# A change to a kernel

A Trainium2 kernel in Tile for eight cores. Each change is traced through the code before it is run; then its result is given, and at the end why.

## The reference

~~~python
import jax, jax.numpy as jnp
from jax import lax
import numpy as np
D_MODEL = 1024
BATCH = 1
SEQ = 512
DEPTH = 2
N_MIXERS = 2
CHUNK = 64
RMS_EPS = 1e-6
RWKV_HEAD = 64
RWKV_HEADS = D_MODEL // RWKV_HEAD
DECAY_LORA = max(32, int(round(1.8 * D_MODEL ** 0.5 / 32)) * 32)
A_LORA = max(32, int(round(1.8 * D_MODEL ** 0.5 / 32)) * 32)
GATE_LORA = max(32, int(round(0.6 * D_MODEL ** 0.8 / 32)) * 32)
GN_EPS = 64e-5
N_SHIFT_MIX = 6
SGU_BLOCK = 128
D_SGU = D_MODEL
SGU_GROUPS = 8
SGU_GROUP_DIM = D_SGU // SGU_GROUPS
LN_EPS = 1e-5
D_FF = -(-8 * D_MODEL // (3 * 256)) * 256
N_A = (DEPTH + 1) // N_MIXERS + (0 if N_MIXERS == 2 else 0)
N_B = DEPTH // N_MIXERS
kernel_name = "rwkv7_sgu_interleaved_sandwich_trunk"
def _rmsnorm(x, g):
    x32 = x.astype(jnp.float32)
    y = x32 * lax.rsqrt(jnp.mean(x32 * x32, axis=-1, keepdims=True) + RMS_EPS)
    return (y * g.astype(jnp.float32)).astype(x.dtype)
def _token_shift(x):
    return jnp.pad(x[:, :-1], ((0, 0), (1, 0), (0, 0)))
def _rwkv7_scan(r, w, k, v, a, b):
    B, T, H, N = r.shape
    def step(S, inp):
        r_t, w_t, k_t, v_t, a_t, b_t = inp
        sa = jnp.einsum('bhij,bhj->bhi', S, a_t)
        S = (S * w_t[:, :, None, :]
             + sa[..., None] * b_t[:, :, None, :]
             + v_t[..., None] * k_t[:, :, None, :])
        y = jnp.einsum('bhij,bhj->bhi', S, r_t)
        return S, y
    xs = tuple(jnp.moveaxis(t, 1, 0) for t in (r, w, k, v, a, b))
    S0 = jnp.zeros((B, H, N, N), jnp.float32)
    _, y = lax.scan(step, S0, xs)
    return jnp.moveaxis(y, 0, 1)
def _rwkv7_time_mix(x, mix, w_rkv, w0, w1, w2, a0, a1, a2, g1, g2,
                    k_k, k_a, r_k, gn_w, gn_b, w_o):
    B, T, D = x.shape
    H, N = RWKV_HEADS, RWKV_HEAD
    f32 = jnp.float32
    xx = _token_shift(x) - x
    xs = x[None] + xx[None] * mix[:, None, None, :]
    r, k, v = jnp.einsum('cbtd,cde->cbte', xs[:3], w_rkv)
    xw, xa, xg = xs[3], xs[4], xs[5]
    w_raw = (w0 + jnp.tanh(xw @ w1) @ w2).astype(f32)
    w_log = -jax.nn.softplus(-w_raw) - 0.5
    decay = jnp.exp(-jnp.exp(w_log))
    a = jax.nn.sigmoid(a0 + (xa @ a1) @ a2)
    g = jax.nn.sigmoid(xg @ g1) @ g2
    heads = lambda t: t.reshape(B, T, H, N).astype(f32)
    kk = heads(k * k_k)
    kk = kk / jnp.maximum(jnp.sqrt(jnp.sum(kk * kk, axis=-1, keepdims=True)), 1e-12)
    k = k * (1.0 + (a - 1.0) * k_a)
    r_h, k_h, v_h, a_h = heads(r), heads(k), heads(v), heads(a)
    y = _rwkv7_scan(r_h, decay.reshape(B, T, H, N), k_h, v_h, -kk, kk * a_h)
    mu = jnp.mean(y, axis=-1, keepdims=True)
    var = jnp.mean(jnp.square(y - mu), axis=-1, keepdims=True)
    y = (y - mu) * lax.rsqrt(var + GN_EPS)
    y = y * gn_w.reshape(H, N).astype(f32) + gn_b.reshape(H, N).astype(f32)
    y = y + jnp.sum(r_h * k_h * r_k.astype(f32), axis=-1, keepdims=True) * v_h
    y = y.reshape(B, T, D).astype(x.dtype)
    return (y * g) @ w_o
def _sgu_mixer(x, w_in, b_in, ln_w, ln_b, ws, bs, w_out):
    B, T, D = x.shape
    h = jax.nn.gelu(x @ w_in + b_in, approximate=False)
    u, v = jnp.split(h, 2, axis=-1)
    v32 = v.astype(jnp.float32)
    mu = jnp.mean(v32, axis=-1, keepdims=True)
    var = jnp.mean(jnp.square(v32 - mu), axis=-1, keepdims=True)
    v = ((v32 - mu) * lax.rsqrt(var + LN_EPS) * ln_w.astype(jnp.float32)
         + ln_b.astype(jnp.float32)).astype(x.dtype)
    n_blk = T // SGU_BLOCK
    vb = v.reshape(B, n_blk, SGU_BLOCK, SGU_GROUPS, SGU_GROUP_DIM)
    chunk_id = jnp.arange(SGU_BLOCK) // CHUNK
    mask = chunk_id[None, :] <= chunk_id[:, None]
    ws_m = jnp.where(mask[None], ws, jnp.zeros((), ws.dtype))
    s = jnp.einsum('gij,bnjgc->bnigc', ws_m, vb) + bs.T[None, None, :, :, None]
    s = s.reshape(B, T, D_SGU)
    return (u * s) @ w_out
def _swiglu(x, w_gate, w_up, w_down):
    return (jax.nn.silu(x @ w_gate) * (x @ w_up)) @ w_down
def setup_float32(seed: int = 0) -> dict:
    key = jax.random.key(0)
    ks = jax.random.split(key, 32)
    D = D_MODEL
    nrm = lambda k, shape, scale: jax.random.normal(k, shape, jnp.float32) * scale
    return {
        "x": nrm(ks[0], (BATCH, SEQ, D), 1.0),
        "norm_gains": 1.0 + nrm(ks[1], (DEPTH, 4, D), 0.1),
        "rwkv_mix": jax.random.uniform(ks[2], (N_A, N_SHIFT_MIX, D), jnp.float32),
        "rwkv_w_rkv": nrm(ks[3], (N_A, 3, D, D), D ** -0.5),
        "rwkv_w0": jax.random.uniform(ks[4], (N_A, D), jnp.float32, -6.5, -1.5),
        "rwkv_w1": nrm(ks[5], (N_A, D, DECAY_LORA), D ** -0.5),
        "rwkv_w2": nrm(ks[6], (N_A, DECAY_LORA, D), 0.5 * DECAY_LORA ** -0.5),
        "rwkv_a0": nrm(ks[7], (N_A, D), 0.1),
        "rwkv_a1": nrm(ks[8], (N_A, D, A_LORA), D ** -0.5),
        "rwkv_a2": nrm(ks[9], (N_A, A_LORA, D), 0.5 * A_LORA ** -0.5),
        "rwkv_g1": nrm(ks[10], (N_A, D, GATE_LORA), D ** -0.5),
        "rwkv_g2": nrm(ks[11], (N_A, GATE_LORA, D), GATE_LORA ** -0.5),
        "rwkv_k_k": 0.85 + nrm(ks[12], (N_A, D), 0.05),
        "rwkv_k_a": 1.0 + nrm(ks[13], (N_A, D), 0.05),
        "rwkv_r_k": -0.04 + nrm(ks[14], (N_A, RWKV_HEADS, RWKV_HEAD), 0.02),
        "rwkv_gn_w": 1.0 + nrm(ks[15], (N_A, D), 0.1),
        "rwkv_gn_b": nrm(ks[16], (N_A, D), 0.02),
        "rwkv_w_o": nrm(ks[17], (N_A, D, D), D ** -0.5),
        "sgu_w_in": nrm(ks[18], (N_B, D, 2 * D_SGU), D ** -0.5),
        "sgu_b_in": nrm(ks[19], (N_B, 2 * D_SGU), 0.02),
        "sgu_ln_w": 1.0 + nrm(ks[20], (N_B, D_SGU), 0.1),
        "sgu_ln_b": nrm(ks[21], (N_B, D_SGU), 0.02),
        "sgu_ws": nrm(ks[22], (N_B, SGU_GROUPS, SGU_BLOCK, SGU_BLOCK), SGU_BLOCK ** -0.5),
        "sgu_bs": 1.0 + nrm(ks[23], (N_B, SGU_GROUPS, SGU_BLOCK), 0.1),
        "sgu_w_out": nrm(ks[24], (N_B, D_SGU, D), D_SGU ** -0.5),
        "ffn_w_gate": nrm(ks[25], (DEPTH, D, D_FF), D ** -0.5),
        "ffn_w_up": nrm(ks[26], (DEPTH, D, D_FF), D ** -0.5),
        "ffn_w_down": nrm(ks[27], (DEPTH, D_FF, D), D_FF ** -0.5),
    }
def reference_float32(x, norm_gains,
              rwkv_mix, rwkv_w_rkv, rwkv_w0, rwkv_w1, rwkv_w2, rwkv_a0, rwkv_a1, rwkv_a2,
              rwkv_g1, rwkv_g2, rwkv_k_k, rwkv_k_a, rwkv_r_k, rwkv_gn_w, rwkv_gn_b, rwkv_w_o,
              sgu_w_in, sgu_b_in, sgu_ln_w, sgu_ln_b, sgu_ws, sgu_bs, sgu_w_out,
              ffn_w_gate, ffn_w_up, ffn_w_down):
    for i in range(DEPTH):
        j = i // N_MIXERS
        h = _rmsnorm(x, norm_gains[i, 0])
        if i % N_MIXERS == 0:
            h = _rwkv7_time_mix(h, rwkv_mix[j], rwkv_w_rkv[j], rwkv_w0[j], rwkv_w1[j],
                                rwkv_w2[j], rwkv_a0[j], rwkv_a1[j], rwkv_a2[j], rwkv_g1[j],
                                rwkv_g2[j], rwkv_k_k[j], rwkv_k_a[j], rwkv_r_k[j],
                                rwkv_gn_w[j], rwkv_gn_b[j], rwkv_w_o[j])
        else:
            h = _sgu_mixer(h, sgu_w_in[j], sgu_b_in[j], sgu_ln_w[j], sgu_ln_b[j],
                           sgu_ws[j], sgu_bs[j], sgu_w_out[j])
        x = x + _rmsnorm(h, norm_gains[i, 1])
        h = _rmsnorm(x, norm_gains[i, 2])
        h = _swiglu(h, ffn_w_gate[i], ffn_w_up[i], ffn_w_down[i])
        x = x + _rmsnorm(h, norm_gains[i, 3])
    return x
_drawn_inputs = setup_float32
def setup_float32(seed=0):
    import zlib
    import numpy as np
    out = dict(_drawn_inputs(seed))
    spreads = {}
    factors = {'rwkv_w1': 3.001,
     'rwkv_w2': 2.974,
     'rwkv_gn_b': 2.967,
     'sgu_b_in': 4.129,
     'sgu_ln_b': 7.808}
    for name, (base, spread) in spreads.items():
        noise = np.random.default_rng([zlib.crc32(name.encode()), seed]).standard_normal(out[name].shape)
        drawn = base * np.exp(spread * noise) if base else spread * noise
        out[name] = __import__('jax').numpy.asarray(drawn.astype(out[name].dtype))
    for name, factor in factors.items():
        out[name] = (out[name] * factor).astype(out[name].dtype)
    return out
def setup_inputs():
    return {k: jnp.asarray(v).astype(jnp.bfloat16) for k, v in setup_float32(0).items()}
def reference(**inputs):
    out = reference_float32(**{k: v.astype(jnp.float32) for k, v in inputs.items()})
    return jax.tree.map(lambda v: v.astype(jnp.bfloat16), out)
~~~

## The kernel

This version passes the check below. Parts that the changes do not touch are left out, as marked.

~~~python
import math
import ml_dtypes
import numpy as np
from concourse import mybir
import concourse.bass as bass
F32 = mybir.dt.float32
BF = mybir.dt.bfloat16
AF = mybir.ActivationFunctionType
OP = mybir.AluOpType
ALL = ("core_a", "core_b", "hbm")
GROUPS = [list(range(8))]
def input_shard_spec():
# ... lines 13 to 33 left out
def kernel(tc, ins, outs):
    nc = tc.nc
    out = outs[0]
    V, S, PE, PL, SP = nc.vector, nc.scalar, nc.tensor, nc.gpsimd, nc.sync
    LAM = math.exp(-0.5)
    from contextlib import ExitStack
    with tc.sbuf_pool(name="sb", bufs=1) as pool, tc.psum_pool(name="ps", bufs=8) as pp, ExitStack() as es:
# ... lines 41 to 43 left out
        def sb(shape, dt=BF, name=None, tag=None):
            cnt[0] += 1
            name = name or f"t{cnt[0]}"
            return cur[0].tile(shape, dt, name=name, tag=tag or name)
        def keep(shape, dt=BF, name=None):
            return pool.tile(shape, dt, name=name)
        def ps(shape=(128, 512), dt=F32):
            cnt[0] += 1
            return pp.tile(list(shape), dt, name=f"ps{cnt[0]}", tag="ps")
        LNE, SIG, SIL, GEL = "natural_log_exp_and_others", "sigmoid_and_others", "silu_and_others", "gelu_and_others"
        SETOF = {AF.Ln: LNE, AF.Exp: LNE, AF.Sigmoid: SIG, AF.Tanh: SIG, AF.Silu: SIL, AF.Gelu: GEL}
# ... lines 55 to 57 left out
        def table(name):
            p_ = S.preload_act_table_set(name)
            for q_ in tstate["last"] or []:
                nosync(p_, q_, "table order")
            tstate.update(set=name, last=[p_], pre=p_)
        def act(o, i, f, **kw):
            if f in SETOF and SETOF[f] != tstate["set"]:
                table(SETOF[f])
            r_ = S.activation(o, i, f, **kw)
            if f in SETOF:
                nosync(r_, tstate["pre"], "table set")
                tstate["last"].append(r_)
            return r_
        sched = {mybir.EngineType.PE, mybir.EngineType.Activation, mybir.EngineType.DVE, mybir.EngineType.Pool}
        with tc.manual_schedule(engines=sched):
            ones = keep([128, 128], name="ones")
            V.memset(ones[:], 1.0)
            ident = keep([128, 128], name="ident")
            PL.affine_select(ident[:], ones[:], pattern=[[1, 128]], compare_op=OP.is_equal, fill=0.0, base=0, channel_multiplier=-1)
            x_sb = sb([64, 1024], name="x_sb")
            SP.dma_start(x_sb[:], ins["x"][0])
# ... lines 79 to 81 left out
            table(LNE)
# ... lines 83 to 85 left out
            SP.dma_start(wl1[:], ins["rwkv_w1"][0].rearrange("(p k) e -> p k e", p=128))
            SP.dma_start(al1[:], ins["rwkv_a1"][0].rearrange("(p k) e -> p k e", p=128))
            SP.dma_start(gl1[:], ins["rwkv_g1"][0].rearrange("(p k) e -> p k e", p=128))
            wr = sb([128, 24, 128], name="wr")
            for c in (1, 2, 0):
                SP.dma_start(wr[:, c * 8:c * 8 + 8, :], ins["rwkv_w_rkv"][0, c].rearrange("(p k) e -> p k e", p=128))
            eps6 = keep([128, 1], F32, name="eps6")
# ... lines 93 to 100 left out
            ep = [sb([128, 4, 66], name=f"ep{g}") for g in range(2)]
            for g in range(2):
                V.memset(ep[g][:, :, 0:1], 1.0)
            zer = keep([128, 128], name="zer")
# ... lines 105 to 109 left out
            cen = sb([128, 128], name="cen")
            V.scalar_tensor_tensor(cen[:], blk[:], -1.0 / 64, ident[:], OP.mult, OP.add)
            nid = sb([128, 128], name="nid")
            V.tensor_scalar(nid[:], ident[:], -1.0, None, OP.mult)
# ... lines 114 to 118 left out
            epsl = keep([128, 1], F32, name="epsl")
            V.memset(epsl[:], 1e-5)
            kbias = sb([128, 1], F32, name="kbias")
            V.memset(kbias[:], 0.5 * 20 * math.log(2.0))
            tab = np.zeros((128, 10, 64), np.float32)
            t64 = np.arange(64)
            for li, b in enumerate([1, 2, 4, 8, 16, 32]):
                m_ = ((t64[:, None] // b) % 2 == 1) & (t64[None, :] // b == t64[:, None] // b - 1)
                tab[:, li, :] = np.tile(m_, (2, 1))
            tab[:, 0, :] *= -1.0
            tab[:, 6, :] = np.tile(tab[0:64, 0, :].T, (2, 1))
            tab[:, 7, :] = -np.tile(t64[:, None] < t64[None, :], (2, 1)).astype(np.float32)
            tab[:, 8, :] = np.tile(t64[:, None] <= t64[None, :], (2, 1))
            tab[:, 9, :] = np.tile(np.eye(64), (2, 1))
            tabd = nc.inline_tensor(np.ascontiguousarray(tab.reshape(128, 640).astype(ml_dtypes.bfloat16)))
            lvm = sb([128, 10, 64], name="lvm")
            SP.dma_start(lvm[:].rearrange("p a b -> p (a b)"), tabd[:])
            id64 = lvm[:, 9, :]
            for i, n in enumerate(["rwkv_w0", "rwkv_a0", "rwkv_k_k", "rwkv_k_a", "rwkv_gn_w", "rwkv_gn_b", "sgu_ln_w", "sgu_ln_b"]):
                SP.dma_start(vrow[i:i + 1, :], ins[n][:, :])
            SP.dma_start(vrow[8:9, :], ins["rwkv_r_k"].rearrange("o h n -> o (h n)"))
            wa2 = sb([128, 128], name="wa2")
            SP.dma_start(wa2[0:64, :], ins["rwkv_w2"][0])
            SP.dma_start(wa2[64:128, :], ins["rwkv_a2"][0])
            g2 = sb([128, 2, 128], name="g2")
            SP.dma_start(g2[:, 0, :], ins["rwkv_g2"][0, 0:128, :])
            SP.dma_start(g2[0:32, 1, :], ins["rwkv_g2"][0, 128:160, :])
# ... lines 146 to 151 stand in the diff
                sq = sb([128, 512])
                act(sq[:], z, AF.Square)
                return sq
            def rstd_of(sq):
                pm = ps([128, 64])
                for k in range(8):
                    PE.matmul(pm[:], lhsT=ones[:], rhs=sq[:, k * 64:(k + 1) * 64], start=(k == 0), stop=(k == 7))
                ln = sb([128, 64], F32)
                act(ln[:], pm[:], AF.Ln, bias=eps6[:], scale=1.0 / 1024)
                rs = sb([128, 64], F32)
                act(rs[:], ln[:], AF.Exp, scale=-0.5)
                return rs[:].unsqueeze(1).to_broadcast([128, 8, 64])
# ... lines 164 to 171 left out
            def postnorm(z, xT, i, n):
# ... lines 173 to 179 left out
                V.tensor_tensor(xn[:], t[:].rearrange("p k t -> p (k t)"), xT[:], OP.add)
                return xn
            def gather(dst, dst_all, src, pat):
                with tc.collective(replica_groups=GROUPS, shared_outs=[dst_all], sems=1) as cc:
                    (recv,) = cc.sems
                    inc = cc.remote_dma_broadcast_einops(dst, src, remote_sem=recv, repeat=pat)
                    cc.wait_inc(recv, inc, acquire=[dst_all])
            def a2a(dst, src, pat):
                with tc.collective(replica_groups=GROUPS, shared_outs=[dst], sems=1) as cc:
                    (recv,) = cc.sems
                    inc = cc.remote_dma_broadcast_einops(dst, src, remote_sem=recv, rearrange=pat)
                    cc.wait_inc(recv, inc, acquire=[dst])
            pc = ps([128, 8, 14], BF)
            for k in range(8):
                PE.transpose(pc[:, k, :], rows[:, k::8], ident[0:14, 0:14])
            px = ps([128, 512], BF)
            for k in range(8):
                PE.transpose(px[:, k * 64:(k + 1) * 64], x_sb[:, k::8], ident[0:64, 0:64])
            cols = keep([128, 8, 14], F32, name="cols")
            V.tensor_copy(cols[:], pc[:])
            def gain(i, n):
                return cols[:, :, i * 4 + n].unsqueeze(2).to_broadcast([128, 8, 64])
            mixB = sb([128, 6, 8, 64], name="mixB")
            for m in (1, 3, 4, 5, 0, 2):
                PL.tensor_copy(mixB[:, m], cols[:, :, 8 + m].unsqueeze(2).to_broadcast([128, 8, 64]))
            h0 = prenorm(px, 0, 0)
            table(SIG)
            def mix_of(eng, m):
                eng.tensor_tensor(um[m][:, :, 2:66], h0[:], mixB[:, m], OP.mult)
                eng.tensor_tensor(dm[m][:, :, 0:64], h0[:], um[m][:, :, 2:66], OP.subtract)
            xs, xa = {}, {}
            def xs_of(eng, m):
                mix_of(eng, m)
                xs[m] = sb([128, 8, 65], name=f"xs{m}")
                eng.tensor_tensor(xs[m][:], dm[m][:, :, 0:65], um[m][:, :, 1:66], OP.add)
                xa[m] = sb([128, 8, 8, 65], name=f"xa{m}")
            lh = sb([128, 3, 65], name="lh")
            lg = sb([128, 3, 8, 65], name="lg")
            V.memset(lh[:, 2, :], 0.0)
            xs_of(V, 1)
            for m in (3, 4, 5):
                mix_of(V, m)
            xs_of(V, 0)
# ... lines 223 to 228 stand in the diff
                    PE.matmul(pl[q:q + n, c, :], lhsT=wt[:, k, o:o + n], rhs=dm[m][:, k, 0:65], start=(k == 0), stop=False)
                    PE.matmul(pl[q:q + n, c, :], lhsT=wt[:, k, o:o + n], rhs=um[m][:, k, 1:66], start=False, stop=(k == 7))
            with tc.collective(replica_groups=GROUPS, shared_outs=[xa[1][:], lg[:], xa[0][:], xa[2][:]], sems=4) as cc:
                pend = []
                def send(dst, src, i, pat):
                    inc = cc.remote_dma_broadcast_einops(dst, src, remote_sem=cc.sems[i], repeat=pat)
                    pend.append((cc.sems[i], inc, dst))
                send(xa[1][:], xs[1][:], 0, "R p k t -> S p k R t")
                mix_of(PL, 2)
                PL.tensor_tensor(xs[2][:], dm[2][:, :, 0:65], um[2][:, :, 1:66], OP.add)
                act(lh[:, 0:2, :], pl[:, 0:2, :], AF.Copy)
                act(lh[0:32, 2, :], pl[0:32, 2, :], AF.Copy)
                send(lg[:], lh[:], 1, "R p c t -> S p c R t")
                send(xa[0][:], xs[0][:], 2, "R p k t -> S p k R t")
                send(xa[2][:], xs[2][:], 3, "R p k t -> S p k R t")
                for s_, inc, dst in pend:
                    cc.wait_inc(s_, inc, acquire=[dst])
            p = ps([128, 16], BF)
            PE.transpose(p[:], vrow[:], ident[0:16, 0:16])
            vc = keep([128, 16], F32, name="vc")
            act(vc[:], p[:], AF.Copy)
            w0, a0, k_k, k_a, gn_w, gn_b, ln_w, ln_b, r_k = [vc[:, i:i + 1] for i in range(9)]
            xT = keep([128, 512], F32, name="xT0")
            V.tensor_copy(xT[:], px[:])
            oka = sb([128, 1], F32, name="oka")
            V.tensor_scalar(oka[:], k_a, -1.0, 1.0, OP.mult, OP.add)
            blkrk = sb([128, 128], name="blkrk")
            V.tensor_scalar(blkrk[:], blk[:], r_k, None, OP.mult)
            def m3(m):
# ... lines 258 to 265 stand in the diff
                    PE.matmul(t[:], lhsT=wr[:, c * 8 + k, :], rhs=xa[c][:, k, 4 * g:4 * g + 4, 0:64], start=(k == 0), stop=(k == 7))
# ... lines 267 to 295 stand in the diff
                ssm[g] = sb([128, 256], F32)
# ... lines 297 to 310 stand in the diff
                rn[g] = sb([128, 256])
                act(rn[g][:], ssm[g][:], AF.Exp, scale=-0.5, bias=kbias[:])
                en[g] = sb([128, 256])
                act(en[g][:], cs[g][:], AF.Exp, scale=LAM)
                act(ep[g][:, :, 1:65], v3(cs[g][:]), AF.Exp, scale=-LAM)
                kk[g] = sb([128, 256])
                V.tensor_tensor(kk[g][:], kkr[g][:], rn[g][:], OP.mult)
                aen[g] = sb([128, 256])
                V.tensor_tensor(aen[g][:], ag[g][:], en[g][:], OP.mult)
                Bt[g] = sb([128, 4, 64])
# ... lines 321 to 498 stand in the diff
        def gate(t):
            PL.tensor_copy(t, lg[0:1, 0, 0, 0:1])
        gate(wo[0:1, 0, 0:1]); gate(wo[0:1, 2, 0:1]); gate(wo[0:1, 4, 0:1]); gate(wo[0:1, 6, 0:1])
        for i in range(1):
# ... lines 503 to 508 stand in the diff
            for wt, nm in ((wgt, "ffn_w_gate"), (wup, "ffn_w_up")):
                src = ins[nm][i].rearrange("(p k) e -> p k e", p=128)
                for q in range(2):
                    SP.dma_start(wt[i][:, 4 * q:4 * q + 4, :], src[:, 4 * q:4 * q + 4, :])
            d = ins["ffn_w_down"][i]
            SP.dma_start(wdn[i][:, 0:2, :], d[0:256, :].rearrange("(k p) e -> p k e", p=128))
            SP.dma_start(wdn[i][0:96, 2, :], d[256:352, :])
        load_ffn(0)
        wiu = keep([128, 8, 128], name="wiu")
        wiv = keep([128, 8, 128], name="wiv")
        gate(wiu[0:1, 0, 0:1]); gate(wiv[0:1, 0, 0:1])
        wiw = ins["sgu_w_in"][0].rearrange("(p k) e -> p k e", p=128)
        SP.dma_start(wiu[:], wiw[:, :, bass.ds(pid_s * 128, 128)])
        SP.dma_start(wiv[:], wiw[:, :, bass.ds(pid_s * 128 + 1024, 128)])
        bv = keep([1, 128], name="bv")
        SP.dma_start(bv[:], ins["sgu_b_in"][:, bass.ds(pid_s * 128 + 1024, 128)])
        ws_sb = keep([128, 128], name="ws_sb")
# ... lines 526 to 531 stand in the diff
        V.tensor_copy(bu[:], p[:])
        b_u = bu[:]
        wsT = keep([128, 128], name="wsT")
        p = ps([128, 128], BF)
        PE.transpose(p[:], ws_sb[:], ident[:])
        V.tensor_copy(wsT[:], p[:])
# ... lines 538 to 540 left out
        PE.matmul(prow[:], lhsT=ones[:, 0:1], rhs=wsT[:], start=True, stop=True)
        rsrow = keep([1, 128], name="rsrow")
        V.tensor_copy(rsrow[:], prow[:])
        lbrow = keep([1, 128], name="lbrow")
        SP.dma_start(lbrow[:], ins["sgu_ln_b"][:, :])
        PE.matmul(prs[:], lhsT=lbrow[:], rhs=rsrow[:], start=True, stop=False)
        PE.matmul(prs[:], lhsT=ones[0:1, :], rhs=bs_sb[:], start=False, stop=True)
        T2 = keep([128, 128], F32, name="T2")
# ... lines 549 to 561 stand in the diff
                for k in range(8):
                    PE.matmul(z[:, d * 64:(d + 1) * 64], lhsT=w[:, k, d::8], rhs=src[:, k, :], start=(k == 0), stop=(k == 7))
            return z
        def gather_h(h, nm):
            hgx = sb([128, 8, 512], name=nm, tag="hgx" if nm != "hs" else "hs")
            gather(hgx[:], hgx[:], h[:], "R p k t -> S p k (R t)")
            return hgx
        def ffn(i, xT):
# ... lines 570 to 575 stand in the diff
                for k in range(8):
                    PE.matmul(pg_[0:n, :], lhsT=wgt[i][:, k, o:o + n], rhs=hgx[:, k, :], start=(k == 0), stop=(k == 7))
                for k in range(8):
                    PE.matmul(pu_[0:n, :], lhsT=wup[i][:, k, o:o + n], rhs=hgx[:, k, :], start=(k == 0), stop=(k == 7))
                sl = sb([128, 512])
# ... lines 581 to 584 left out
            table(LNE)
            rec = []
            for hf in range(2):
                part = sb([128, 4, 512], name=f"part{i}_{hf}", tag=f"part{hf}")
                for d4 in range(4):
                    d = hf * 4 + d4
                    pd = ps()
                    for m, (ac, n) in enumerate(acts):
                        PE.matmul(pd[:], lhsT=wdn[i][0:n, m, d::8], rhs=ac[0:n, :], start=(m == 0), stop=(m == 2))
                    if d4 % 2 == 0:
                        V.tensor_copy(part[:, d4, :], pd[:])
                    else:
                        act(part[:, d4, :], pd[:], AF.Copy)
                rc = sb([128, 8, 4, 64], name=f"rec{i}_{hf}", tag=f"rec{hf}")
# ... lines 599 to 601 left out
            for hf in range(2):
                for r in range(8):
                    PE.matmul(z[:, hf * 256:(hf + 1) * 256], lhsT=ident[:], rhs=rec[hf][:, r].rearrange("p d t -> p (d t)"), start=(r == 0), stop=(r == 7))
# ... lines 605 to 609 left out
        table(GEL)
        hs_ = gather_h(h, "hs")
        pvt = [ps([128, 128]) for _ in range(4)]
        vg = sb([128, 4, 128], F32, name="vg")
        st = sb([128, 2, 4], F32, name="st")
        for t in range(4):
            for k in range(8):
                PE.matmul(pvt[t][:], lhsT=hs_[:, k, t * 128:(t + 1) * 128], rhs=wiv[:, k, :], start=(k == 0), stop=False)
            PE.matmul(pvt[t][:], lhsT=ones[0:1, :], rhs=bv[:], start=False, stop=True)
# ... lines 619 to 628 left out
        table(LNE)
        sm = sb([128, 8], F32)
        V.tensor_reduce(sm[:], stg[:].rearrange("p r e -> p e r"), mybir.AxisListType.X, OP.add)
# ... lines 632 to 639 left out
        act(rsl[:], var[:], AF.Exp, scale=-0.5)
# ... lines 641 to 646 left out
        V.scalar_tensor_tensor(sgt[:], psg[:], ln_w, T2[:].unsqueeze(1).to_broadcast([128, 4, 128]), OP.mult, OP.add)
# ... lines 648 to 651 left out
        z = out_proj(wout, ug2)
# ... lines 653 to 657 left out
        for k in range(8):
            PE.transpose(po[:, k * 128:(k + 1) * 128], xb[:, k * 64:(k + 1) * 64], ident[:])
# ... lines 660 to 663 left out
        SP.dma_start(out[0].rearrange("(r t) d -> t r d", t=64), og[:])
~~~

## The check

Each version is built for the chip and then run in the instruction-level simulator with its race detector on. The run must end, and the outputs must be finite and agree with the reference within bounds. A version can fail by a data race, a semaphore race, a deadlock, NaN or inf, wrong values, a read of memory that it has not written, or a refusal by the build. The simulator fills memory that was never written with NaN and refuses most reads of bytes that still belong to an earlier tile. Tile gives a tile its slot at its first write; tiles of one tag take their slots in the order in which the code first writes them, while other ready work may be reordered; a deadlock over slots is found when the kernel is built.

## Change 1, to the kernel above

~~~diff
--- before.py
+++ after.py
@@ -146,6 +146,12 @@
             pid_s = SP.partition_id()
             burow = keep([1, 128], name="burow")
             SP.dma_start(burow[:], ins["sgu_b_in"][:, bass.ds(pid_s * 128, 128)])
+            wz = sb([128, 512], name="wz")
+            PL.memset(wz[:], 0.0)
+            def warm(n):
+                pz_ = ps()
+                for _ in range(n):
+                    PE.matmul(pz_[:], lhsT=ones[:], rhs=wz[:], start=True, stop=True)
             def v3(ap):
                 return ap.rearrange("p (k t) -> p k t", t=64)
             def square_of(z):
@@ -223,6 +229,7 @@
             for m in (2,):
                 xs[m] = sb([128, 8, 65], name=f"xs{m}")
                 xa[m] = sb([128, 8, 8, 65], name=f"xa{m}")
+            warm(8)
             pl = ps([128, 3, 65])
             for wt, o, n, c, q, m in ((wl1, 0, 64, 0, 0, 3), (al1, 0, 64, 0, 64, 4), (gl1, 0, 128, 1, 0, 5), (gl1, 128, 32, 2, 0, 5)):
                 for k in range(8):
@@ -258,8 +265,8 @@
                 return m.unsqueeze(1).to_broadcast([128, 4, 64])
             HR = [slice(0, 64), slice(64, 128)]
             G2 = range(2)
-            def fix(t):
-                V.tensor_tensor(t[:, :, 1:8, 0], t[:, :, 1:8, 0], t[:, :, 0:7, 64], OP.add)
+            def fix(eng, t):
+                eng.tensor_tensor(t[:, :, 1:8, 0], t[:, :, 1:8, 0], t[:, :, 0:7, 64], OP.add)
             def proj(c, g):
                 t = ps([128, 256])
                 for k in range(8):
@@ -267,29 +274,34 @@
                 return t
             def f2(t):
                 return t.rearrange("p c t -> p (c t)")
-            pk, kkr, ksq = [None] * 2, [None] * 2, [None] * 2
-            fix(xa[1])
+            pk, kkr, ksq, ssm = ([None] * 2 for _ in range(4))
+            en, rn, kk, aen, At, Bt, ka, kp, Kt, rt, Rt, rk, pr, pv, vt = ([None] * 2 for _ in range(15))
+            sg = [sb([128, 256], F32) for g in G2]
+            ag = [sb([128, 256]) for g in G2]
+            cs = [sb([128, 256], F32) for g in G2]
+            def pairs(dst, lhs, rhs, start=True):
+                for c in range(4):
+                    for r in HR:
+                        PE.matmul(dst[r, c, :], lhsT=lhs(r, c), rhs=rhs(r, c), start=start, stop=True, skip_group_check=not start)
+            fix(V, xa[1])
             for g in G2:
                 pk[g] = proj(1, g)
+            fix(V, lg)
+            lw_ = sb([64, 8, 64], name="lw_")
+            act(lw_[:], lg[0:64, 0, :, 0:64], AF.Tanh)
+            for g in G2:
                 kkr[g] = sb([128, 256])
                 V.tensor_scalar(kkr[g][:], pk[g][:], k_k, None, OP.mult)
                 ksq[g] = sb([128, 256])
                 V.tensor_tensor(ksq[g][:], kkr[g][:], kkr[g][:], OP.mult)
-            fix(lg)
-            lw_ = sb([64, 8, 64], name="lw_")
-            act(lw_[:], lg[0:64, 0, :, 0:64], AF.Tanh)
             pw_, pa_ = ps(), ps()
             PE.matmul(pw_[:], lhsT=wa2[0:64, :], rhs=lw_[:], start=True, stop=True)
             PE.matmul(pa_[:], lhsT=wa2[64:128, :], rhs=lg[64:128, 0, :, 0:64], start=True, stop=True)
-            sg = [sb([128, 256], F32) for g in G2]
-            ag = [sb([128, 256]) for g in G2]
-            cs = [sb([128, 256], F32) for g in G2]
             for g in G2:
                 act(sg[g][:], pw_[:, g * 256:g * 256 + 256], AF.Sigmoid, bias=w0)
             for g in G2:
                 act(ag[g][:], pa_[:, g * 256:g * 256 + 256], AF.Sigmoid, bias=a0)
             table(LNE)
-            ssm = [None] * 2
             for g in G2:
                 pss = ps([128, 256])
                 PE.matmul(pss[:], lhsT=blk[:], rhs=ksq[g][:], start=True, stop=True)
@@ -297,14 +309,12 @@
                 V.tensor_scalar(ssm[g][:], pss[:], 1e-24, None, OP.max)
             for g in G2:
                 V.tensor_tensor_scan(cs[g][:], cmask[:], sg[g][:], 0.0, OP.mult, OP.add)
-            fix(xa[0])
-            en, rn, kk, aen, At, Bt, ka, kp, Kt, rt, Rt, rk = ([None] * 2 for _ in range(12))
-            pr = [None] * 2
             for g in G2:
                 ka[g] = sb([128, 256])
                 V.tensor_scalar(ka[g][:], ag[g][:], k_a, oka[:], OP.mult, OP.add)
                 kp[g] = sb([128, 256])
                 V.tensor_tensor(kp[g][:], pk[g][:], ka[g][:], OP.mult)
+            fix(PL, xa[0])
             for g in G2:
                 pr[g] = proj(0, g)
                 act(ssm[g][:], ssm[g][:], AF.Ln, scale=float(2 ** 20))
@@ -321,178 +331,189 @@
                 V.tensor_tensor(f2(Bt[g][:]), kk[g][:], aen[g][:], OP.mult)
                 At[g] = sb([128, 4, 64])
                 V.tensor_tensor(At[g][:], v3(kk[g][:]), ep[g][:, :, 0:64], OP.mult)
+            gh = sb([128, 2, 8, 64], name="gh")
             for g in G2:
                 rt[g] = sb([128, 256])
                 act(rt[g][:], pr[g][:], AF.Copy)
+            act(gh[:, 0], lg[:, 1, :, 0:64], AF.Sigmoid)
+            act(gh[0:32, 1], lg[0:32, 2, :, 0:64], AF.Sigmoid)
+            table(LNE)
             LT = [sb([128, 4, 64]) for g in G2]
-            X, XT, pX, pXT = ([None] * 2 for _ in range(4))
-            def pairs(dst, lhs, rhs, start=True):
-                for c in range(4):
-                    for r in HR:
-                        PE.matmul(dst[r, c, :], lhsT=lhs(r, c), rhs=rhs(r, c), start=start, stop=True, skip_group_check=not start)
-            for g in G2:
-                pL, pLT = ps([128, 4, 64]), ps([128, 4, 64])
-                pairs(pLT, lambda r, c: Bt[g][r, c, :], lambda r, c: At[g][r, c, :])
+            X, XT, pX, pXT, pLT, pz, Z = ([None] * 2 for _ in range(7))
+            dg, MT, QT, KD, VV, RA, RU, BD, PT = ([sb([128, 4, 64], name=f"{n}{g}") for g in G2]
+                                                  for n in ("dg", "MT", "QT", "KD", "VV", "RA", "RU", "BD", "PT"))
+            for g in G2:
+                pL, pLT[g] = ps([128, 4, 64]), ps([128, 4, 64])
+                pairs(pLT[g], lambda r, c: Bt[g][r, c, :], lambda r, c: At[g][r, c, :])
                 pairs(pL, lambda r, c: At[g][r, c, :], lambda r, c: Bt[g][r, c, :])
-                V.tensor_tensor(LT[g][:], pLT[:], m3(lvm[:, 7, :]), OP.mult)
+                V.tensor_tensor(LT[g][:], pLT[g][:], m3(lvm[:, 7, :]), OP.mult)
                 X[g] = sb([128, 4, 64], name=f"X0_{g}")
                 XT[g] = sb([128, 4, 64], name=f"XT0_{g}")
                 V.tensor_tensor(X[g][:], pL[:], m3(lvm[:, 0, :]), OP.mult)
-                V.tensor_tensor(XT[g][:], pLT[:], m3(lvm[:, 6, :]), OP.mult)
                 V.tensor_tensor(X[g][:], X[g][:], m3(id64), OP.add)
+                PL.tensor_tensor(dg[g][:], ep[g][:, :, 64:65].to_broadcast([128, 4, 64]), m3(id64), OP.mult)
+                V.tensor_tensor(XT[g][:], LT[g][:], m3(lvm[:, 6, :]), OP.mult)
                 V.tensor_tensor(XT[g][:], XT[g][:], m3(id64), OP.add)
-                pX[g], pXT[g] = ps([128, 4, 64]), ps([128, 4, 64])
-                PE.matmul(f2(pX[g][:]), lhsT=ident[:], rhs=f2(X[g][:]), start=True, stop=True, skip_group_check=True)
-                PE.matmul(f2(pXT[g][:]), lhsT=ident[:], rhs=f2(XT[g][:]), start=True, stop=True, skip_group_check=True)
-            def level(li, g):
-                pz = ps([128, 4, 64])
-                Z = sb([128, 4, 64], name=f"Z{li}_{g}")
-                Xo, XTo = X[g], XT[g]
-                pairs(pz, lambda r, c: LT[g][r, c, :], lambda r, c: Xo[r, c, :])
-                V.tensor_tensor(Z[:], pz[:], m3(lvm[:, li, :]), OP.mult)
-                if li < 5:
-                    pairs(pX[g], lambda r, c: XTo[r, c, :], lambda r, c: Z[r, c, :], start=False)
-                    X[g] = sb([128, 4, 64], name=f"X{li}_{g}")
-                    act(X[g][:], pX[g][:], AF.Copy)
-                pairs(pXT[g], lambda r, c: Z[r, c, :], lambda r, c: XTo[r, c, :], start=False)
-                XT[g] = sb([128, 4, 64], name=f"XT{li}_{g}")
-                act(XT[g][:], pXT[g][:], AF.Copy)
-            dg = [sb([128, 4, 64], name=f"dg{g}") for g in G2]
-            BP = [sb([128, 4, 2, 64], name=f"BP{g}") for g in G2]
-            RH = [sb([128, 4, 2, 64], name=f"RH{g}") for g in G2]
-            KD = [sb([128, 4, 64], name=f"KD{g}") for g in G2]
-            VV = [sb([128, 4, 64], name=f"VV{g}") for g in G2]
-            MT = [sb([128, 4, 64], name=f"MT{g}") for g in G2]
-            QT = [sb([128, 4, 64], name=f"QT{g}") for g in G2]
-            pv, vt = [None] * 2, [None] * 2
-            def fill0(g):
-                PL.tensor_tensor(dg[g][:], ep[g][:, :, 64:65].to_broadcast([128, 4, 64]), m3(id64), OP.mult)
+            fix(PL, xa[2])
+            def evac(dst, lhs, rhs, mask=None):
+                pt = ps([128, 4, 64])
+                pairs(pt, lhs, rhs)
+                if mask is None:
+                    act(dst[:], pt[:], AF.Copy)
+                else:
+                    V.tensor_tensor(dst[:], pt[:], m3(lvm[:, mask, :]), OP.mult)
+            def f_kr(g):
                 Kt[g] = sb([128, 4, 64])
                 V.tensor_tensor(f2(Kt[g][:]), kp[g][:], en[g][:], OP.mult)
                 Rt[g] = sb([128, 4, 64])
                 V.tensor_tensor(Rt[g][:], v3(rt[g][:]), ep[g][:, :, 1:65], OP.mult)
                 rk[g] = sb([128, 256])
                 PL.tensor_tensor(rk[g][:], rt[g][:], kp[g][:], OP.mult)
-                if g == 0:
-                    fix(xa[2])
+            def f_v(g):
                 pv[g] = proj(2, g)
                 vt[g] = sb([128, 4, 64])
                 act(f2(vt[g][:]), pv[g][:], AF.Copy)
-            def fill1(g):
-                pt = ps([128, 4, 64])
-                pairs(pt, lambda r, c: At[g][r, c, :], lambda r, c: nid[r, r])
-                act(RH[g][:, :, 0, :], pt[:], AF.Copy)
-                pm = ps([128, 4, 64])
-                pairs(pm, lambda r, c: Kt[g][r, c, :], lambda r, c: At[g][r, c, :])
-                V.tensor_tensor(MT[g][:], pm[:], m3(lvm[:, 7, :]), OP.mult)
-                pt = ps([128, 4, 64])
-                pairs(pt, lambda r, c: vt[g][r, c, :], lambda r, c: cen[r, r])
-                act(VV[g][:], pt[:], AF.Copy)
-            def fill2(g):
-                pt = ps([128, 4, 64])
-                pairs(pt, lambda r, c: Bt[g][r, c, :], lambda r, c: dg[g][r, c, :])
-                act(BP[g][:, :, 0, :], pt[:], AF.Copy)
-                pt = ps([128, 4, 64])
-                pairs(pt, lambda r, c: Bt[g][r, c, :], lambda r, c: Rt[g][r, c, :])
-                V.tensor_tensor(BP[g][:, :, 1, :], pt[:], m3(lvm[:, 8, :]), OP.mult)
-            def fill3(g):
-                pu = ps([128, 4, 64])
-                pairs(pu, lambda r, c: MT[g][r, c, :], lambda r, c: VV[g][r, c, :])
-                act(RH[g][:, :, 1, :], pu[:], AF.Copy)
-                pt = ps([128, 4, 64])
-                pairs(pt, lambda r, c: Kt[g][r, c, :], lambda r, c: dg[g][r, c, :])
-                act(KD[g][:], pt[:], AF.Copy)
-            def fill4(g):
-                pt = ps([128, 4, 64])
-                pairs(pt, lambda r, c: Kt[g][r, c, :], lambda r, c: Rt[g][r, c, :])
-                V.tensor_tensor(QT[g][:], pt[:], m3(lvm[:, 8, :]), OP.mult)
-            for li, fill in zip(range(1, 6), (fill0, fill1, fill2, fill3, fill4)):
+            def f_ra(g):
+                evac(RA[g], lambda r, c: At[g][r, c, :], lambda r, c: nid[r, r])
+            def f_mt(g):
+                evac(MT[g], lambda r, c: Kt[g][r, c, :], lambda r, c: At[g][r, c, :], 7)
+            def f_vv(g):
+                evac(VV[g], lambda r, c: vt[g][r, c, :], lambda r, c: cen[r, r])
+            def f_bd(g):
+                evac(BD[g], lambda r, c: Bt[g][r, c, :], lambda r, c: dg[g][r, c, :])
+            def f_kd(g):
+                evac(KD[g], lambda r, c: Kt[g][r, c, :], lambda r, c: dg[g][r, c, :])
+            def f_pt(g):
+                evac(PT[g], lambda r, c: Bt[g][r, c, :], lambda r, c: Rt[g][r, c, :], 8)
+            def f_qt(g):
+                evac(QT[g], lambda r, c: Kt[g][r, c, :], lambda r, c: Rt[g][r, c, :], 8)
+            def f_ru(g):
+                evac(RU[g], lambda r, c: MT[g][r, c, :], lambda r, c: VV[g][r, c, :])
+            gg = sb([128, 512])
+            gb = sb([128, 512])
+            gw = sb([128, 512])
+            def f_gg(g):
+                pg = ps([128, 256])
+                o = slice(g * 256, g * 256 + 256)
+                PE.matmul(pg[:], lhsT=g2[:, 0, :], rhs=gh[:, 0, 4 * g:4 * g + 4, :], start=True, stop=False)
+                PE.matmul(pg[:], lhsT=g2[0:32, 1, :], rhs=gh[0:32, 1, 4 * g:4 * g + 4, :], start=False, stop=True)
+                act(gg[:, o], pg[:], AF.Copy)
+            def f_gb(g):
+                pb = ps([128, 256])
+                o = slice(g * 256, g * 256 + 256)
+                PE.matmul(pb[:], lhsT=blkrk[:], rhs=rk[g][:], start=True, stop=True)
+                V.tensor_tensor(gb[:, o], pb[:], f2(vt[g][:]), OP.mult)
+                PL.tensor_scalar(gb[:, o], gb[:, o], gn_b, None, OP.add)
+                PL.tensor_tensor(gb[:, o], gb[:, o], gg[:, o], OP.mult)
+                PL.tensor_scalar(gw[:, o], gg[:, o], gn_w, None, OP.mult)
+            fills = {1: ([f_kr, f_ra], [f_v]), 2: ([f_mt, f_gg], [f_kd, f_pt]), 3: ([f_vv], [f_bd, f_gb]), 4: ([f_ru], [f_qt]), 5: ([], [])}
+            for li in range(1, 6):
                 for g in G2:
-                    level(li, g)
-                    fill(g)
+                    pz[g] = ps([128, 4, 64])
+                    Z[g] = sb([128, 4, 64], name=f"Z{li}_{g}")
+                    pairs(pz[g], lambda r, c: LT[g][r, c, :], lambda r, c: X[g][r, c, :])
+                    if li == 1:
+                        pX[g], pXT[g] = ps([128, 4, 64]), ps([128, 4, 64])
+                        PE.matmul(f2(pX[g][:]), lhsT=ident[:], rhs=f2(X[g][:]), start=True, stop=True, skip_group_check=True)
+                        PE.matmul(f2(pXT[g][:]), lhsT=ident[:], rhs=f2(XT[g][:]), start=True, stop=True, skip_group_check=True)
+                for g in G2:
+                    V.tensor_tensor(Z[g][:], pz[g][:], m3(lvm[:, li, :]), OP.mult)
+                for f in fills[li][0]:
+                    for g in G2:
+                        f(g)
+                for g in G2:
+                    XTo = XT[g]
+                    if li < 5:
+                        pairs(pX[g], lambda r, c: XTo[r, c, :], lambda r, c: Z[g][r, c, :], start=False)
+                        X[g] = sb([128, 4, 64], name=f"X{li}_{g}")
+                        act(X[g][:], pX[g][:], AF.Copy)
+                    pairs(pXT[g], lambda r, c: Z[g][r, c, :], lambda r, c: XTo[r, c, :], start=False)
+                    XT[g] = sb([128, 4, 64], name=f"XT{li}_{g}")
+                    act(XT[g][:], pXT[g][:], AF.Copy)
+                for f in fills[li][1]:
+                    for g in G2:
+                        f(g)
             PhT = sb([128, 8, 64], name="PhT")
             GT = sb([128, 8, 64], name="GT")
             pS = ps([128, 7, 64])
-            pY = [None] * 2
+            pY, W, U = [None] * 2, [None] * 2, [None] * 2
+            acc = dict(start=False, skip_group_check=True)
             PE.matmul(pS[:, 0:4, :], lhsT=zer[:], rhs=cmask[:], start=True, stop=True, skip_group_check=True)
             PE.matmul(pS[:, 4:7, :], lhsT=zer[:], rhs=cmask[:, 0:192], start=True, stop=True, skip_group_check=True)
-            for g in G2:
-                pwu = ps([128, 4, 128])
-                pairs(pwu, lambda r, c: XT[g][r, c, :], lambda r, c: RH[g][r, c, :, :])
-                wu = sb([128, 4, 2, 64], name=f"WU{g}")
-                act(wu[:, :, 0, :], pwu[:, :, 0:64], AF.Copy)
-                V.tensor_copy(wu[:, :, 1, :], pwu[:, :, 64:128])
-                pp2 = ps([128, 4, 128])
-                pairs(pp2, lambda r, c: wu[r, c, 0, :], lambda r, c: BP[g][r, c, :, :])
+            for c in range(7):
+                for r in HR:
+                    PE.matmul(pS[r, c, :], lhsT=KD[c // 4][r, c % 4, :], rhs=VV[c // 4][r, c % 4, :], stop=False, **acc)
+            pwW = [ps([128, 4, 64]) for g in G2]
+            pwU = [ps([128, 4, 64]) for g in G2]
+            for g in G2:
+                pairs(pwU[g], lambda r, c: XT[g][r, c, :], lambda r, c: RU[g][r, c, :])
+                pairs(pwW[g], lambda r, c: XT[g][r, c, :], lambda r, c: RA[g][r, c, :])
+                W[g] = sb([128, 4, 64], name=f"W{g}")
+                U[g] = sb([128, 4, 64], name=f"U{g}")
+                V.tensor_copy(U[g][:], pwU[g][:])
+                act(W[g][:], pwW[g][:], AF.Copy)
+            for g in G2:
                 gs = slice(g * 4, g * 4 + 4)
-                V.tensor_tensor(PhT[:, gs, :], pp2[:, :, 0:64], dg[g][:], OP.add)
-                V.tensor_tensor(GT[:, gs, :], pp2[:, :, 64:128], Rt[g][:], OP.add)
+                for c in range(4):
+                    for r in HR:
+                        if g * 4 + c < 7:
+                            PE.matmul(pS[r, g * 4 + c, :], lhsT=BD[g][r, c, :], rhs=U[g][r, c, :], stop=(g + c == 0), **acc)
+                pPh = ps([128, 4, 64])
+                pairs(pPh, lambda r, c: W[g][r, c, :], lambda r, c: BD[g][r, c, :])
+                V.tensor_tensor(PhT[:, gs, :], pPh[:], dg[g][:], OP.add)
+            for g in G2:
+                gs = slice(g * 4, g * 4 + 4)
+                pG = ps([128, 4, 64])
+                pairs(pG, lambda r, c: W[g][r, c, :], lambda r, c: PT[g][r, c, :])
+                V.tensor_tensor(GT[:, gs, :], pG[:], Rt[g][:], OP.add)
+            for g in G2:
                 pY[g] = ps([128, 4, 64])
                 PE.matmul(f2(pY[g][:]), lhsT=zer[:], rhs=cmask[:], start=True, stop=True, skip_group_check=True)
+            def y_local(g):
                 for c in range(4):
-                    cc_ = g * 4 + c
                     for r in HR:
-                        if cc_ < 7:
-                            PE.matmul(pS[r, cc_, :], lhsT=BP[g][r, c, 0, :], rhs=wu[r, c, 1, :], start=False, stop=False, skip_group_check=True)
-                            PE.matmul(pS[r, cc_, :], lhsT=KD[g][r, c, :], rhs=VV[g][r, c, :], start=False, stop=(cc_ == 0), skip_group_check=True)
-                for c in range(4):
-                    cc_ = g * 4 + c
-                    for r in HR:
-                        PE.matmul(pY[g][r, c, :], lhsT=wu[r, c, 1, :], rhs=BP[g][r, c, 1, :], start=False, stop=False, skip_group_check=True)
-                        PE.matmul(pY[g][r, c, :], lhsT=VV[g][r, c, :], rhs=QT[g][r, c, :], start=False, stop=(cc_ == 0), skip_group_check=True)
-            gh = sb([128, 2, 8, 64], name="gh")
-            for c, n in ((0, 128), (1, 32)):
-                ge = sb([128, 8, 64], F32, name=f"ge{c}")
-                act(ge[0:n], lg[0:n, 1 + c, :, 0:64], AF.Exp, scale=-1.0)
-                PL.tensor_scalar(ge[0:n], ge[0:n], 1.0, None, OP.add)
-                with nc.allow_low_precision("sigmoid of the gate"):
-                    V.reciprocal(gh[0:n, c], ge[0:n])
-            pg = ps()
-            PE.matmul(pg[:], lhsT=g2[:, 0, :], rhs=gh[:, 0], start=True, stop=False)
-            PE.matmul(pg[:], lhsT=g2[0:32, 1, :], rhs=gh[0:32, 1], start=False, stop=True)
-            gg = sb([128, 512])
-            act(gg[:], pg[:], AF.Copy)
-            pb = ps()
-            gb = sb([128, 512])
-            for g in G2:
-                o = slice(g * 256, g * 256 + 256)
-                PE.matmul(pb[:, o], lhsT=blkrk[:], rhs=rk[g][:], start=True, stop=True)
-                V.tensor_tensor(gb[:, o], pb[:, o], f2(vt[g][:]), OP.mult)
-            V.scalar_tensor_tensor(gb[:], gb[:], gn_b, gg[:], OP.add, OP.mult)
-            gw = sb([128, 512])
-            V.tensor_scalar(gw[:], gg[:], gn_w, None, OP.mult)
+                        PE.matmul(pY[g][r, c, :], lhsT=U[g][r, c, :], rhs=PT[g][r, c, :], stop=False, **acc)
+                        PE.matmul(pY[g][r, c, :], lhsT=VV[g][r, c, :], rhs=QT[g][r, c, :], stop=(g + c == 0), **acc)
             ST = sb([128, 7, 64], name="ST")
             y4 = sb([128, 512], name="y4")
-            def finish(g):
+            yt, rsv = [None] * 2, [None] * 2
+            def norm_a(g):
                 o = slice(g * 256, g * 256 + 256)
                 pYf = f2(pY[g][:])
                 ysq = sb([128, 256])
                 act(ysq[:], pYf, AF.Square)
-                yt = sb([128, 256])
-                V.tensor_tensor(yt[:], pYf, gw[:, o], OP.mult)
                 pvar = ps([128, 256])
                 PE.matmul(pvar[:], lhsT=blk[:], rhs=ysq[:], start=True, stop=True)
                 lnv = sb([128, 256], F32)
                 act(lnv[:], pvar[:], AF.Ln, bias=epsg[:], scale=1.0 / 64)
-                rsv = sb([128, 256])
-                act(rsv[:], lnv[:], AF.Exp, scale=-0.5)
-                V.tensor_tensor(yt[:], yt[:], rsv[:], OP.mult)
-                V.tensor_tensor(y4[:, o], yt[:], gb[:, o], OP.add)
+                rsv[g] = sb([128, 256])
+                act(rsv[g][:], lnv[:], AF.Exp, scale=-0.5)
+                yt[g] = sb([128, 256])
+                V.tensor_tensor(yt[g][:], pYf, gw[:, o], OP.mult)
+            def norm_b(g):
+                o = slice(g * 256, g * 256 + 256)
+                V.tensor_tensor(yt[g][:], yt[g][:], rsv[g][:], OP.mult)
+                V.tensor_tensor(y4[:, o], yt[g][:], gb[:, o], OP.add)
             for c in range(7):
                 V.tensor_copy(ST[:, c, :], pS[:, c, :])
                 for r in HR:
                     if c < 6:
-                        PE.matmul(pS[r, c + 1, :], lhsT=PhT[r, c + 1, :], rhs=ST[r, c, :], start=False, stop=True, skip_group_check=True)
+                        PE.matmul(pS[r, c + 1, :], lhsT=PhT[r, c + 1, :], rhs=ST[r, c, :], stop=True, **acc)
                 for r in HR:
-                    PE.matmul(pY[(c + 1) // 4][r, (c + 1) % 4, :], lhsT=ST[r, c, :], rhs=GT[r, c + 1, :], start=False, stop=True, skip_group_check=True)
+                    PE.matmul(pY[(c + 1) // 4][r, (c + 1) % 4, :], lhsT=ST[r, c, :], rhs=GT[r, c + 1, :], stop=True, **acc)
+                if c < 2:
+                    y_local(c)
                 if c == 4:
-                    finish(0)
-            finish(1)
+                    norm_a(0)
+            norm_a(1)
+            norm_b(0)
+            norm_b(1)
             yg = keep([128, 8, 64], name="yg")
             a2a(yg[:], y4[:], "R p (S t) -> S p R t")
         wo = keep([128, 8, 1024], name="wo")
         wov = ins["rwkv_w_o"][0].rearrange("(k p) e -> p k e", p=128)
         wu_ = ins["sgu_w_out"][0].rearrange("(k p) e -> p k e", p=128)
+        wout = keep([128, 8, 1024], name="wout")
         wgt = [keep([128, 8, 352], name=f"wg{i}") for i in range(1)]
         wup = [keep([128, 8, 352], name=f"wu{i}") for i in range(1)]
         wdn = [keep([128, 3, 1024], name=f"wd{i}") for i in range(1)]
@@ -503,6 +524,8 @@
             for t in (wgt[i], wup[i]):
                 gate(t[0:1, 0, 0:1]); gate(t[0:1, 4, 0:1])
             gate(wdn[i][0:1, 0, 0:1]); gate(wdn[i][0:1, 2, 0:1])
+        for q in range(4):
+            gate(wout[0:1, 2 * q, 0:1])
         for q in range(4):
             SP.dma_start(wo[:, 2 * q:2 * q + 2, :], wov[:, 2 * q:2 * q + 2, :])
         def load_ffn(i):
@@ -526,6 +549,8 @@
         SP.dma_start(ws_sb[:], ins["sgu_ws"][0, 0])
         bs_sb = keep([1, 128], name="bs_sb")
         SP.dma_start(bs_sb[:], ins["sgu_bs"][0])
+        for q in range(4):
+            SP.dma_start(wout[:, 2 * q:2 * q + 2, :], wu_[:, 2 * q:2 * q + 2, :])
         p = ps([128, 1], BF)
         PE.transpose(p[:], burow[:], ident[0:1, 0:1])
         bu = keep([128, 1], F32, name="bu")
@@ -549,13 +574,9 @@
         V.tensor_copy(T2[:], prs[:])
         phase.close()
         cur[0] = es.enter_context(tc.sbuf_pool(name="phB", bufs=1, reuse_waits="tile"))
-        wout = sb([128, 8, 1024], name="wout")
-        for q in range(4):
-            SP.dma_start(wout[:, 2 * q:2 * q + 2, :], wu_[:, 2 * q:2 * q + 2, :])
         wgt.append(sb([128, 8, 352], name="wg1"))
         wup.append(sb([128, 8, 352], name="wu1"))
         wdn.append(sb([128, 3, 1024], name="wd1"))
-        load_ffn(1)
         def out_proj(w, src):
             z = ps()
             for d in range(8):
@@ -570,6 +591,13 @@
             h = prenorm(xT, i, 2)
             table(SIL)
             hgx = gather_h(h, f"hf{i}")
+            if i == 0:
+                for t in (wgt[1], wup[1]):
+                    for q in (0, 4):
+                        PL.tensor_copy(t[0:1, q, 0:1], hgx[0:1, 0, 0:1])
+                for q in (0, 2):
+                    PL.tensor_copy(wdn[1][0:1, q, 0:1], hgx[0:1, 0, 0:1])
+                load_ffn(1)
             acts = []
             for m, (o, n) in enumerate(((0, 128), (128, 128), (256, 96))):
                 pg_, pu_ = ps(), ps()
~~~

### Trace

1. Hunks in order.
 - Adds `wz`, `warm`; later `warm(8)` takes one "ps" bank.
 - `fix` takes an engine; `fix(xa[0])` and `fix(xa[2])` move to Pool.
 - k/lora work is reordered; names move up.
 - The gate becomes two `AF.Sigmoid` activations into `gh` with a table switch.
 - The triangular inverse is rewritten: `LT`, `X`, `XT` seeds, levels, fills, separate `RA/RU/BD/PT` in place of `RH/BP`.
 - `pS`, `pY`, `W`, `U` phases and the norm are split.
 - `wout` moves to the kept pool with gates; its DMAs move before `phase.close()`.
 - `load_ffn(1)` moves into `ffn(0)`, behind Pool copies from `hgx`.

2. `warm(8)`: `PL.memset(wz[:], 0.0)` covers all [128,512], and `ones` is set by `V.memset(ones[:], 1.0)`. The output [128,512] F32 is 2 KiB, exactly one bank. Each matmul has `start=True`, so no stale bits matter. Nobody reads `pz_`; its lifetime ends with its eighth write.

3. `fix(PL, t)`: does Pool touch PSUM? `xa[0]` and `xa[2]` are `sb` tiles, so no. Output `t[:, :, 1:8, 0]` and second input `t[:, :, 0:7, 64]` are different columns (0 and 64 of 65). `fix(PL, xa[0])` precedes `proj(0, g)`; `fix(PL, xa[2])` precedes `f_v`, which calls `proj(2, g)`. Tile orders the cross-engine read. All four callers pass an engine.

4. Gate: `act(gh[:, 0], lg[:, 1, :, 0:64], AF.Sigmoid)` finds the state at LNE, so `act` calls `table(SIG)`; then `table(LNE)` returns before the later Ln and Exp. `gh[0:32, 1]` is the only part of row 1 written and `f_gg` reads only `gh[0:32, 1, ...]`. Its matmul shapes: `g2[0:32,1,:]` against 4×64 columns, output 256. `fix(V, lg)` comes before. It is the same function as 1/(1+exp(-x)).

5. PSUM slots: does any first write find eight live tiles? At level 1, `pz[0..1]`, `pX[0..1]` and `pXT[0..1]` make 6; `pL`, `pLT` have all their readers earlier, and each fill adds one or a pair whose evacuation follows immediately: 7 or at most 8. At level 3 the six remain only until the two Z multiplies, which precede the fills. At the end, `pS` 1, then `pwW`/`pwU` 4 gives 5; with `pXT` already copied to `XT`. Later `pS` + `pY` 2 + `pvar` = 4. All readers of a freed tile precede the next first write in code order, so no cycle shows.

6. Seeds of the inverse. Before: `V.tensor_tensor(XT[g][:], pLT[:], m3(lvm[:, 6, :]), OP.mult)`. After: `V.tensor_tensor(XT[g][:], LT[g][:], m3(lvm[:, 6, :]), OP.mult)`. Is `LT` interchangeable with `pLT` under mask 6? `LT` is `pLT * lvm[:, 7]`, and `tab[:, 7, :] = -np.tile(t64[:, None] < t64[None, :], ...)`. For row 0, column 1, table 7 is -1. Table 0 is built with b=1, so m_[1,0] is 1, then `tab[:, 0, :] *= -1.0` makes it -1, and only afterwards `tab[:, 6, :] = np.tile(tab[0:64, 0, :].T, (2, 1))` copies it, so table 6 at [0,1] is -1 too. The old value is -pLT[0,1]. The new value is (-pLT[0,1])·(-1) = +pLT[0,1]. The diff has no hunk that alters the table.

7. Does `X` flip with it? `X` still uses `pL * lvm[:, 0]`, that is -pL[1,0], plus the identity. `pL[1,0]` is the transpose entry of `pLT[0,1]`. So X[1,0] = -N and XT[0,1] = +N, where XT is meant to be the transpose of X. All 32 pairs of each 64-token chunk (rows 0,2,…,62) carry this flip; every other off-diagonal is zero in both.

8. Is it repaired later? `pXT` starts from `ident` times this `XT`, and each level only adds `pairs(pXT[g], Z, XTo, start=False)`. At level 1, `pX` gains XTo-transposed times Z, so `X` becomes wrong as well; levels 2 to 5 carry both. The final `XT` is the left operand of `pwU` and `pwW`, which feed `U`, `W`, `PhT`, `GT`, `pS` and `pY`. No line recomputes the seed, so the sign error reaches y4 and the output, and stays finite.

9. How large? N is the product of unit-norm kk of adjacent tokens, times a (near 0.5). The token shift mixes neighbouring rows, with mixes uniform in [0,1], so adjacent keys correlate at about 0.25; N is near 0.1 and the error 2N near 0.2 on each pair. It alters U and the carried state, then passes through group norm and a sandwich norm of unit scale. That is an error of some percent in the first branch, spread through the later layers. The bounds are not printed, so a loose one could absorb it.

10. PSUM accumulation in `pS`: the second zeroing matmul has `start=True`. The Trainium skill's PSUM page states it clears bits of the bank in the written quadrants, so columns 0:4 lose their bits while holding 0. The first `KD`·`VV` matmul overwrites zero there and sets bits on each quadrant; `BD`·`U` and `PhT`·`ST` then add. The sums are unaffected. Chunk 1 of `pY[0]` gets its `ST`·`GT` term at c=0 before `y_local(0)`; addition is order-free, and that page gives `last_mm` no effect. Chunks 1 to 3 are complete at c=2, before `norm_a(0)` at c=4.

11. Other splits: Pool's `gb` and `gw` work reads `gb`, `gg`, and `vc` scalars, all SBUF. `f_gg` (level 2) precedes `f_gb` (level 3), and `rk`, `vt` come from level 1. `dg` precedes `f_bd`. `RA`, `RU`, `BD`, `PT` have full writes before their pairs.

12. `wout`: four gate copies touch rows 0, 2, 4, 6 before the four DMAs, so each DMA is ordered after the `lg` collective. The 16 KiB now coexists with the first phase, whose total cannot be formed from the printed lines; `BP`/`RH` give back 4 KiB. `load_ffn(1)` runs after the lists are appended; its six DMA targets each contain a copied element.

13. Forecast: the slots, ordering and first-write questions close in the printed code. The certain fault is the doubled negative mask in the `XT` seed, present on every schedule. Expected result: finite output that differs from the reference; the remaining doubt is only whether the bound is wide enough.

Verdict before the run: it gives wrong values (chance of passing: 14 in 100).

### Result

The version gave wrong values.

~~~text
AssertionError: relative error 7.048214e-02 > 2e-2
assert 0.07048213641794329 < 0.02
~~~

## Trying a fix

Step 6 found it: `LT` already carries the minus of table 7, and table 6 adds another, so the `XT` seed flips sign; hence relative error 7.048214e-02 against 2e-2. Table 6 must be positive, which keeps the new read of `LT`; no other printed line reads that table.

~~~diff
--- before.py
+++ after.py
@@ -127,5 +127,5 @@
                 tab[:, li, :] = np.tile(m_, (2, 1))
             tab[:, 0, :] *= -1.0
-            tab[:, 6, :] = np.tile(tab[0:64, 0, :].T, (2, 1))
+            tab[:, 6, :] = -np.tile(tab[0:64, 0, :].T, (2, 1))
             tab[:, 7, :] = -np.tile(t64[:, None] < t64[None, :], (2, 1)).astype(np.float32)
             tab[:, 8, :] = np.tile(t64[:, None] <= t64[None, :], (2, 1))
~~~

Table 6 becomes +1 at [0, 1], so `LT` times it is -pLT[0, 1], and `XT` is again the transpose of `X`. Levels 1 to 5 use tables 1 to 5, and `MT` uses table 7, all untouched. No tile, slot or order changes. A smaller value fault could still hide behind 7.048214e-02, such as in the gate or the norm, but their printed algebra matches the earlier version. Chance of passing: 95 in 100.

The patched version passed the check.

The pass confirms that the sign of table 6 was the value fault that the check saw; the patched version was not run on a chip. The patch cures the fault and gives up nothing: the `XT` seed still reads `LT`, and no order is added. Reading `pLT[g]` again in the `XT` seed would also do, but it would undo that line of the change.

## Why change 1 failed

A product of masks equals the masked raw result only if their signs multiply to the intended sign. This follows from the two table lines and the seed line. Before the change the seed took the raw `pLT`, so the minus entered once. The rule comes from the code's arithmetic alone, so a chip would compute the same wrong sign.

The trace in hindsight. The forecast was right, and by the true cause: step 6 decided it, with steps 7 and 8 carrying the sign to the output.

Step 5 miscounts with "7 or at most 8": in code order the level 1 fills follow both Z multiplies, so `pz` is done; `pX` and `pXT` make 4, and a fill for both groups adds 2, giving 6.

Step 12 says "`BP`/`RH` give back 4 KiB" per partition, but the new `RA`, `RU`, `BD`, `PT` take 8 × 512 bytes, the same 4 KiB, so that exchange returns nothing.

Step 9's size was an estimate; the result settles its doubt, as the error is about 3.5 times the bound. The pass of the patched version also settles the slot, space and ordering doubts for the check.

To carry over. When a masked product takes an already masked tile in place of the raw PSUM result, multiply the signs of both masks at one nonzero entry and compare with the old product.
